# A change to a kernel

A Trainium2 kernel in raw Bass. Each change is traced through the code before it is run; then its result is given, and at the end why.

## The inputs

From the reference program:

~~~python
D_MODEL = 2048
BATCH = 1
SEQ = 256
DEPTH = 1
HEAD_DIM = 128
DIL_GROUPS = ((128, 1), (512, 4), (2048, 16))
HEADS_PER_DIL_GROUP = 4
N_HEADS_A = HEADS_PER_DIL_GROUP * len(DIL_GROUPS)
N_HEADS_B = 4
WIDTH_A = N_HEADS_A * HEAD_DIM
WIDTH_B = N_HEADS_B * HEAD_DIM
A_OUT = HEADS_PER_DIL_GROUP * HEAD_DIM
D_IN = 3 * WIDTH_A + 3 * WIDTH_B + 2 * D_MODEL
D_FF = 5632
CONV_WIDTH = 3
PLE_DIM = 256
BLOCK = 128
RMS_EPS = 1e-6
ALIBI_MAX = 8.0
DEPTH_2 = 2
CTX_LEN = 256
GRID_W = 64
EPS = 1e-6
POOL_WINDOWS = (2, 4, 8, 16)
POOL_W = D_MODEL // 2
POOL_GROUP = POOL_W // len(POOL_WINDOWS)
CONV_W = D_MODEL // 2
CONV_K = 3
EVEN_IN = 2 * POOL_W + 4 * CONV_W
HG_DK = 128
HG_HEADS = D_MODEL // HG_DK
HG_DV = D_MODEL // HG_HEADS
HG_K = HG_HEADS * HG_DK
HG_V = HG_HEADS * HG_DV
ODD_IN = 3 * HG_K + 2 * HG_V
CHUNK = 64
N_EVEN = (DEPTH_2 + 1) // 2
N_ODD = DEPTH_2 // 2
_drawn_inputs = setup_inputs
def setup_inputs(seed=0):
    out = dict(first_inputs(seed))
    for name, value in second_inputs(seed + 1).items():
        if name != "x":
            out[name + "_2"] = value
    return out
def setup_inputs(seed=0):
    import zlib
    import numpy as np
    out = dict(_drawn_inputs(seed))
    spreads = {}
    factors = {'conv_b': 6.645,
     'ctx_2': 4.322,
     'c_ctx_2': 5.385,
     'ada_b_2': 5.484,
     'post_g_2': 4.877,
     'ev_pool_scale_2': 5.483,
     'ev_conv_b_2': 33.071,
     'od_onorm_g_2': 7.424,
     'lb_logits_2': 4.428}
    for name, (base, spread) in spreads.items():
        noise = np.random.default_rng([zlib.crc32(name.encode()), seed]).standard_normal(out[name].shape)
        drawn = base * np.exp(spread * noise) if base else spread * noise
        out[name] = __import__('jax').numpy.asarray(drawn.astype(out[name].dtype))
    for name, factor in factors.items():
        out[name] = (out[name] * factor).astype(out[name].dtype)
    return out
~~~

## The kernel

This version passes the check below. Parts that the changes do not touch are left out, as marked.

~~~python
import numpy as np
import concourse.bass as bass
from concourse import mybir
F32 = mybir.dt.float32
F32R = mybir.dt.float32r
BF16 = mybir.dt.bfloat16
I32 = mybir.dt.int32
ALU = mybir.AluOpType
ACT = mybir.ActivationFunctionType
AX = mybir.AxisListType
D = 2048
T = 256
NT = D // 128
# ... lines 14 to 37 left out
class Chunk:
    pass
class Step:
    pass
class Group:
# ... lines 43 to 49 stand in the diff
        self.n_lo = {"dve": 0, "pool": 0}
    def stream(self, src, kt, cols, split, wide):
        ch = Chunk()
        ch.src, ch.kt, ch.cols, ch.i = src, kt, cols, None
        ch.c, ch.rate = len(self.chunks), self.rate
        ch.slot, ch.landed = ch.c % RING, 16 * (ch.c // RING + 1)
        ch.wide = wide
        ch.muls, ch.sums, ch.outs, ch.turns, ch.loads = [], [], [], [], []
        if split:
            ch.i = len(self.splits)
# ... lines 60 to 62 left out
            self.splits.append(ch)
            at = self.splits[ch.i - AHEAD].c if ch.i >= AHEAD else 0
# ... lines 65 to 67 left out
        ch.n = self.products
        self.chunks.append(ch)
        return ch
    def group(self, name, W, c0, cols, K, N, tm=False, raw=False, wide=False, part=None):
        kt = min(K, 1024 // cols)
        first = part is None or part[0] == 0
        G = Group()
        G.cols, G.K, G.kt, G.N, G.tm, G.raw, G.wide, G.first = cols, K, kt, N, tm, raw, wide, first
        G.j0, G.j1 = part or (0, K // kt)
        if first:
            G.s = self.sets % 2
            self.sets += 1
            G.use = self.uses[G.s]
            self.uses[G.s] += 1
        else:
            old = self.by[name[:-1]]
            G.s, G.use = old.s, old.use
        G.freed, G.base = G.use + 1, 2 * G.s
        G.halves, G.early = range(0), ()
        G.chunks = []
        for j in range(G.j0, G.j1):
            rows = W[j * kt * 128:(j + 1) * kt * 128, c0:c0 + cols]
            G.chunks.append(self.stream(rows.rearrange("(k p) c -> p k c", p=128), kt, cols, not raw, N > T))
        G.done = G.chunks[-1].n
        self.by[name] = G
        return G
    def modulate(self, W):
        steps = [(l, pair, n) for l in range(2) for pair in range(6) for n in range(16)]
        muls = []
        for i, (l, pair, n) in enumerate(steps):
# ... lines 98 to 100 left out
            x.src = W[l][n * 128:(n + 1) * 128, pair * 1024:(pair + 1) * 1024]
            x.vectors = 2 if l == 0 or pair < 4 else 1
            steps[i] = x
            muls += [(x, v) for v in range(x.vectors)]
        self.steps = steps
# ... lines 106 to 111 stand in the diff
                    break
                due -= 1
                m += 1
                ch.muls.append((x, v, m))
                x.count, x.c = m, ch.c
                if x.n == 15 and v == x.vectors - 1:
# ... lines 118 to 120 left out
                    if x.pair == 5:
                        out = max(ch.c, 0 if x.l else self.by["down0"].chunks[0].c) + 2 * lag
# ... lines 123 to 133 left out
def schedule(A):
    p = Plan()
    p.rate = 0.55
    for g in range(12):
        p.group(f"in{g}", A["w_in"], g * 512, 512, NT, T, tm=g in (6, 7, 8, 11))
    p.rate = 0.55
    for g in range(8):
        p.group(f"gate{g}", A["w_in"], 6144 + g * 512, 512, NT, T, tm=True)
    p.pool_every, p.rate = 3, 0.0
    for g in range(4):
        p.group(f"ba{g}", A["w_ba"], g * 512, 512, 4, T, tm=True)
# ... lines 145 to 151 stand in the diff
            p.group(f"up{2 * g + half}", A["w_up"], half * DFF + g * 256, 256, NT, T, wide=True)
    p.rate = 0.75
    for g in range(4):
        p.group(f"down{g}", A["w_down"], g * 512, 512, NF, T, tm=True)
    p.rate = 0.0
    for g in range(4):
        p.group(f"ple{g}", A["w_ple_in"], g * 512, 512, 2, T, tm=True, raw=True)
    for g in range(4):
        p.group(f"pg{g}", A["w_ple_gate"], g * 512, 512, NT, T, tm=True)
    W = A["ev_w_in"]
    p.rate = 1.75
    for j in range(4):
        G = p.group(f"av{j}", W, 256 * j, 256, NT, 2 * T)
        if j == 0:
            G.halves, G.early = range(3), ((0, 1), (1, 1))
        p.group(f"bx{j}", W, 2048 + 256 * j, 256, NT, 2 * T)
        p.group(f"pw{j}", A["ev_pool_w"][j], 0, 256, 2, 2 * T)
        p.group(f"bc{j}", W, 4096 + 256 * j, 256, NT, 2 * T)
        p.group(f"bb_{j}", W, 3072 + 256 * j, 256, NT, 2 * T)
        p.group(f"bg{j}", W, 5120 + 256 * j, 256, NT, 2 * T)
        p.group(f"ag{j}", W, 1024 + 256 * j, 256, NT, 2 * T)
    p.rate = 0.0
    for g in range(4):
        G = p.group(f"ev{g}", A["ev_w_out"], g * 512, 512, NT, 2 * T, tm=True)
        G.base = 4 * (1 - g % 2)
        if g == 3:
            G.halves, G.early = range(5, 8), (0, 1)
    p.rate = 0.0
    W = A["od_w_in"]
    for j in range(8):
        p.group(f"q{j}", W, 6144 + 256 * j, 256, NT, T)
        if j == 0:
            p.group(f"g{j}", W, 8192 + 256 * j, 256, NT, T)
        p.group(f"v{j}", W, 4096 + 256 * j, 256, NT, 2 * T, tm=True)
        p.group(f"zf{j}", W, 256 * j, 256, NT, 2 * T)
        if j > 0:
            p.group(f"g{j}", W, 8192 + 256 * j, 256, NT, T)
        p.group(f"zb{j}", W, 2048 + 256 * j, 256, NT, 2 * T)
    W = A["od_w_out"]
    for g in range(2):
        p.group(f"o{g}", W, g * 512, 512, NT, T, tm=True, part=(0, 7))
# ... lines 193 to 199 stand in the diff
        p.places.setdefault(ch.place, []).append(ch)
    return p
class Norm:
    def __init__(self, m, row, at, blocks, parts):
        S = m.S
        self.blocks, self.parts = blocks, parts
        self.ss = m.SN[:, at:at + blocks * parts].rearrange("p (b j) -> p b j", b=blocks)
        self.rs = m.SN[:, at + blocks * parts:at + blocks * (parts + 1)]
        self.s_sq, self.s_sum = S(row + "_sq"), S(row + "_sum")
        self.s_root, self.s_rs = S(row + "_root"), S(row + "_rs")
        self.n_sq, self.n = m.norms.get(row, (0, 0))
        m.norms[row] = (self.n_sq + blocks * parts, self.n + 1)
class Split:
    def __init__(self, m, row, hi, lo, n):
        S = m.S
        self.hi, self.lo, self.n = hi, lo, n
        self.s_h, self.s_l = S(row + "_h"), S(row + "_l")
        self.n_l = m.rows.get(row, 0)
        m.rows[row] = self.n_l + n
class Turned(Split):
    def __init__(self, m, row, hi, lo, scaled, hn, t, both=None, third=7):
        super().__init__(m, row, hi, lo, NT)
        self.both = both
        S = m.S
# ... lines 224 to 227 left out
        m.turns[row] = (self.n_p + NT, self.n_n + 4 * scaled)
# ... lines 229 to 236 left out
class Memory:
    def __init__(self, nc, A):
        self.nc, self.A = nc, A
        self.sems, self.norms, self.rows, self.turns, self.whole = {}, {}, {}, {}, {}
        S = self.S = self.sem
        self.base = (nc.sbuf_base + 31) // 32 * 32
        self.plan = schedule(A)
        self.PS = [nc.alloc_psum_tensor(f"ps{i}", [128, 512], F32) for i in range(8)]
# ... lines 245 to 256 left out
        self.ji = self.sb("ji", [128, 2, 512], BF16, at)
# ... lines 258 to 263 left out
        self.G = self.sb("G", [128, 128], F32, at + 0.75)
        self.Sv = self.sb("S", [128, 32], F32, at + 1.25)
# ... lines 266 to 277 left out
        self.H = self.sb("H", [128, 2, D], F32, at)
# ... lines 279 to 283 left out
        Uh, Ul = self.halves("U", NT, T, F)
        self.na = Norm(self, "norm", 0, 2, 4)
        self.xt = self.sb("xt", [128, NT, T], F32, F + 80)
# ... lines 287 to 289 left out
        self.U = Split(self, "half", cut(Uh), cut(Ul), NT)
# ... lines 291 to 305 left out
        YBh, YBl = self.halves("YB", 4, T, F + 8)
        self.YA = Split(self, "half", cut(YAh), cut(YAl), 4)
        self.YB = Split(self, "half", cut(YBh), cut(YBl), 4)
        self.MIXh, self.MIXl = self.halves("MIX", NT, T, F + 32)
        self.mt1 = self.sb("mt1", [128, 2, 512], F32, F + 120)
        self.mt2 = self.sb("mt2", [128, 2, 512], F32, F + 124)
# ... lines 312 to 318 stand in the diff
                        self.sb("hnb", [128, 2, 2, 512], F32, F + 104), None, lambda k: V[:, :, k, :])
        self.ACh, self.ACl = self.halves("AC", NF, T, F + 32)
        self.cg = self.sb("cg", [128, 2, T], F32, F + 120)
        self.cv = self.sb("cv", [128, 2, T], F32, F + 122)
        self.us = [self.sb(f"us{i}", [128, 2, T], F32, F + 124 + 2 * i) for i in range(2)]
# ... lines 324 to 326 left out
        self.nc_ = Norm(self, "norm", 0, 2, 4)
        self.PF = self.sb("PF", [128, 2, T], F32, F + 120)
        self.E = self.sb("E", [128, 2, D], F32, F + 96)
        self.HCh, self.HCl = self.halves("HC", NT, 2 * T, F + 32)
        self.XG = Turned(self, "half", cut(self.HCh, 0, T), cut(self.HCl, 0, T), False, None, None, third=6)
# ... lines 332 to 334 left out
        self.ne = Norm(self, "normc", 10, 2, 4)
        self.XC = Turned(self, "half", cut(self.HCh, T, 2 * T), cut(self.HCl, T, 2 * T), True,
                         self.sb("hne", [128, 2, 2, 512], F32, F), self.ring("te", F + 8), third=6)
        self.nd = Norm(self, "norm", 20, 2, 4)
        self.X0 = Turned(self, "half", cut(self.HCh, 0, T), cut(self.HCl, 0, T), True,
                         self.sb("hnd", [128, 2, 2, 512], F32, F + 12), self.ring("td", F + 20), third=6)
        N = 2 * T
        self.CC = self.sb("CC", [128, NT, N], F32, F + 96)
# ... lines 343 to 352 left out
        self.XO = Split(self, "half", cut(self.HCh), cut(self.HCl), NT)
# ... lines 354 to 356 left out
        self.nf = Norm(self, "norm", 0, 2, 4)
        self.nfc = Norm(self, "normc", 10, 2, 4)
        self.ng = Norm(self, "norm", 20, 2, 4)
        self.nh = Norm(self, "norm", 0, 2, 4)
        hn, t = self.sb("hnf", [128, 2, 2, 512], F32, F + 16), self.ring("tf", F + 24)
        self.X1 = Turned(self, "half", cut(self.HCh, 0, T), cut(self.HCl, 0, T), True, hn, t)
        self.X1c = Turned(self, "half", cut(self.HCh, T, N), cut(self.HCl, T, N), True, hn, t)
# ... lines 364 to 374 left out
        self.OH, self.OL = self.halves("O", NT, T, F + 96)
        self.KD = self.hB[:, :, :].rearrange("p h (a b) -> p h a b", a=4)
        self.BL = [self.hB[:, h, 0:T].rearrange("p (n c) -> p n c", c=64) for h in range(2)]
        self.rst = self.cst[:, CB["rst"]:CB["rst"] + 512]
        self.Y1 = self.sb("Y1", [128, 2, D], F32, F + 32)
        self.GT1 = self.sb("GT1", [128, 128], F32, F + 27)
        scratch = nc.dram_tensor("gains", (128, 128), F32)
# ... lines 382 to 388 stand in the diff
        return self.sems[name]
    def sb(self, name, shape, dt, kb):
        return self.nc.alloc_sbuf_tensor_at(name, shape, dt, offset=self.base + int(round(kb * 1024)))
    def halves(self, name, n, width, kb):
# ... lines 393 to 412 left out
class Engine:
    def __init__(self, m, e):
        self.m, self.S, self.e, self.plan = m, m.S, e, m.plan
# ... lines 416 to 426 left out
    def chunks(self, name, prep=None, ahead=0, upto=None):
        G = self.plan.by[name]
        for j, ch in enumerate(G.chunks[:upto]):
            if prep is not None:
                prep.upto(min((G.j0 + j + 1) * G.kt - 1 + ahead, G.K - 1))
            self.upto(ch.c)
            self.pump()
            if self.serial and G.N == 512:
                self.pump()
            self.modulate(ch)
        return G
    def upto(self, c):
        if c > self.made:
            self.made = c
            self.splits(c)
    def early(self, name):
        self.upto(self.plan.by[name].chunks[0].c)
    def modulate(self, ch):
        pass
def sync(m, e):
    S, plan = m.S, m.plan
    x = m.A["x"].rearrange("(b p) d -> p b d", p=128)
    for ch in plan.chunks:
        if ch.c >= RING:
            old = plan.chunks[ch.c - RING]
            if old.i is None:
                e.wait_ge(S("mm"), old.n)
# ... lines 454 to 457 left out
        if ch.c in H_AT:
            j = H_AT.index(ch.c)
            e.dma_start(m.H[:, :, 512 * j:512 * j + 512], x[:, :, 512 * j:512 * j + 512]).then_inc(S(f"x{j}"), 16)
        for st in ch.loads:
            if st.i >= ADA_SLOTS:
                e.wait_ge(S("ada_mul"), plan.steps[st.i - ADA_SLOTS].count)
# ... lines 464 to 470 stand in the diff
class Pool(Engine):
    def splits(self, c):
        m, S, e = self.m, self.S, self.e
        for ch in self.plan.places.get(c, ()):
# ... lines 475 to 479 left out
def gpsimd(m, e):
    S, A, plan = m.S, m.A, m.plan
    P = Pool(m, e)
    G = plan.by["in5"]
    e.wait_ge(S(f"set{G.s}"), G.freed)
    e.dma_start(m.bias[:, :, :, :], A["bias"].rearrange("p (a b c) -> p a b c", a=3, b=2)).then_inc(S("ld_bias"), 16)
    e.wait_ge(S("mm"), plan.by["gate5"].done)
    for g in range(6, 8):
        G = P.chunks(f"gate{g}")
# ... lines 489 to 491 left out
    e.wait_ge(S("mm"), G.done)
    e.dma_start(m.gb_b[:, :], A["g_mix_post"].to_broadcast([128, D])).then_inc(S("ld_gb"), 16)
    for g in range(4):
        P.chunks(f"ba{g}")
        G = P.chunks(f"bb{g}")
        e.wait_ge(S(f"set{G.s}"), G.freed)
        e.tensor_tensor(m.mt1[:, :, :], m.mt1[:, :, :], m.mt2[:, :, :], ALU.add).then_inc(S("mix_sum"), 1)
    e.wait_ge(S("mm"), plan.by[f"up{2 * NUP - 1}"].done)
# ... lines 500 to 502 left out
    G = plan.by["ple3"]
    e.wait_ge(S(f"set{G.s}"), G.freed)
# ... lines 505 to 508 left out
    e.wait_ge(S("mm"), plan.by["av0"].done)
# ... lines 510 to 513 left out
    e.wait_ge(S("mm"), plan.by["ag3"].done)
    e.wait_ge(S("cc"), 8)
    e.dma_start(m.CX2[:, :, :], ctx).then_inc(S("ld_cx"), 16)
    e.wait_ge(S("mm"), plan.by["ev0"].done)
# ... lines 518 to 525 left out
    e.wait_ge(S("mm"), plan.by["zb7"].done)
    e.dma_start(m.gb_i[:, :], m.gain_row(1, 0).to_broadcast([128, D])).then_inc(S("ld_gb"), 16)
class Operand:
# ... lines 529 to 533 left out
    def begin(self):
        if self.turn is not None:
            for k in range(3):
                self.turn(k)
# ... lines 538 to 545 left out
class Tensor(Engine):
    halfway = False
    def splits(self, c):
        pass
    def group(self, name, X, late=None, begun=True):
        m, S, e = self.m, self.S, self.e
        G = self.plan.by[name]
# ... lines 553 to 569 left out
        def products(j, ws, blocks, wait=True):
            for k in range(G.kt):
# ... lines 572 to 576 left out
                for t in range(1 if G.raw else 2 if G.wide else 3):
                    for i in blocks:
                        i, half = i if isinstance(i, tuple) else (i, None)
# ... lines 580 to 595 left out
                        mm = e.matmul(o, a, b, start=first and t == 0, stop=last, skip_group_check=True)
            return mm
        held = {}
        for j, ch in enumerate(G.chunks):
# ... lines 600 to 603 left out
            if j in G.halves:
                if not held:
                    for x in G.halves:
                        held[x] = weights(G.chunks[x])
                        mm = products(x, held[x], first, begun)
                    mm.then_inc(S("early"), 1)
# ... lines 610 to 612 left out
                mm = products(j, held[j], second)
            else:
                self.pump()
                mm = products(j, weights(ch), blocks)
            mm.then_inc(S("mm"), 1)
            self.modulate(ch)
    def modulate(self, ch):
        m, S, e = self.m, self.S, self.e
        for l, pair, vectors, count in ch.sums:
# ... lines 622 to 625 left out
            for i in range(2):
                for v in range(vectors):
                    r, at = 64 * i + 32 * v, 23 - 2 * (2 * pair + i) - v
                    mm = e.matmul(m.PS[6 + l][r:r + 24, :], m.one[:, at:at + 24], m.acc[v][:, 512 * i:512 * i + 512],
                                  start=pair == 0, stop=pair == 5, skip_group_check=True)
            mm.then_inc(S("ada_sum"), 1)
# ... lines 632 to 634 left out
        m, S, e = self.m, self.S, self.e
# ... lines 636 to 639 left out
    def turn(self, X, k, ready=None):
        m, S, e = self.m, self.S, self.e
        if k % 4 == 0:
            if X.scaled:
                e.wait_ge(X.s_n, X.n_n + k // 4 + 1)
            else:
                e.wait_ge(S("res"), 8 * RESIDUAL["c"] + 2 * (k // 4) + 2)
# ... lines 647 to 665 left out
        m, S, e = self.m, self.S, self.e
# ... lines 667 to 675 left out
        m, S, e = self.m, self.S, self.e
        e.wait_ge(S("mods"), l + 1)
        e.transpose(m.PS[(4, 6)[l]][:, 0:128], m.G[:, :], m.ident).then_inc(S("gt"), 1)
    def attention_a(self):
        m, S, e = self.m, self.S, self.e
        G, G2 = self.plan.by["in8"], self.plan.by["in7"]
        for n in range(8):
# ... lines 683 to 688 left out
            e.wait_ge(S(f"set{G.s}"), G.freed)
            e.wait_ge(S(f"set{G2.s}"), G2.freed)
# ... lines 691 to 713 left out
    def attention_b(self):
        m, S, e = self.m, self.S, self.e
        tri = m.cst[:, CB["tri"]:CB["tri"] + 128]
        B = m.PS[7]
        G, G2 = self.plan.by["in11"], self.plan.by["in10"]
        for h in range(4):
            for _ in range(2 + (h > 0)):
                yield
            e.wait_ge(S(f"set{G.s}"), G.freed)
            e.wait_ge(S(f"set{G2.s}"), G2.freed)
# ... lines 724 to 744 left out
    def direction(self, j, d):
        m, S, e = self.m, self.S, self.e
        n = 2 * j + d
        PS = m.PS
# ... lines 749 to 764 left out
        def states(h):
# ... lines 766 to 768 left out
            e.wait_ge(S(f"set{G.s}"), G.freed)
# ... lines 770 to 811 left out
        m, S, e = self.m, self.S, self.e
# ... lines 813 to 820 left out
def tensor(m, e):
    S, plan = m.S, m.plan
    P = Tensor(m, e)
# ... lines 824 to 833 left out
    P.beside = [scales()]
    for g in range(9):
        P.group(f"in{g}", X)
    P.beside = [P.attention_a()]
# ... lines 838 to 853 left out
    P.beside = [mix()]
# ... lines 855 to 877 left out
    P.beside = [context()]
# ... lines 879 to 883 left out
    e.wait_ge(m.XC.s_l, m.XC.n_l + NT)
# ... lines 885 to 896 left out
    P.serial = True
    XQ = P.turned(m.X1)
    works, reads = [], []
    for j in range(8):
        P.group(f"q{j}", XQ)
        if j == 0:
            first = []
            def begin():
                for _ in range(4):
                    yield
                P.gains(1)
                yield
                yield
                yield
                first.append(P.turned(m.X1c))
                yield
# ... lines 913 to 935 left out
        P.group(name, X, late=14)
class Halver:
    def __init__(self, X, high, low=None, start=None):
        self.X, self.high, self.low, self.start, self.at, self.begun = X, high, low, start, 0, 0
    def begin(self, k):
        while self.start is not None and self.begun <= min(k, self.X.n - 1):
            self.start(self.begun)
            self.begun += 1
    def upto(self, k):
        while self.at <= min(k, self.X.n - 1):
            self.begin(self.at + 4)
            (self.low or self.high)(self.at)
            self.at += 1
class Scalar(Engine):
    def __init__(self, m, e):
        super().__init__(m, e)
        self.squares, self.place, self.done = 0, [None, None], {}
    def splits(self, c):
        m, S, e = self.m, self.S, self.e
        for ch in self.plan.places.get(c, ()):
            n = ch.kt * ch.cols
            e.wait_ge(S(f"raw{ch.slot}"), ch.landed)
            if ch.i >= SPLIT:
                e.wait_ge(S("mm"), self.plan.splits[ch.i - SPLIT].n)
            e.activation(m.whi[ch.i % SPLIT][:, 0:n], m.raw[ch.slot][:, 0:n], ACT.Copy).then_inc(S("hi"), 1)
    def modulate(self, ch):
        m, S, e = self.m, self.S, self.e
# ... lines 963 to 967 left out
    def square(self, nm, b, j, src, junk):
        e, x = self.e, self.squares % 2
        if self.place[x] is not None:
            e.wait_ge(*self.place[x])
        e.activation(junk[:, x, :], src, ACT.Square, accum_out=nm.ss[:, b, j:j + 1]).then_inc(nm.s_sq, 1)
        self.done[nm.s_sq.name] = self.done.get(nm.s_sq.name, 0) + 1
        self.place[x] = (nm.s_sq, self.done[nm.s_sq.name])
        self.squares += 1
    def root(self, nm):
        m, e = self.m, self.e
        e.wait_ge(nm.s_sum, nm.n + 1)
        e.activation(nm.rs, nm.rs, ACT.Sqrt, scale=1.0 / D, bias=m.eps).then_inc(nm.s_root, 1)
# ... lines 980 to 1001 left out
        m, S, e = self.m, self.S, self.e
# ... lines 1003 to 1008 left out
    def plain(self, G, dst, scale):
        m, S, e = self.m, self.S, self.e
        e.wait_ge(S("mm"), G.done)
        for i in range(2):
            a = e.activation(dst(i), m.PS[G.base + i][:, :], ACT.Copy, scale=scale(i))
        a.then_inc(S(f"set{G.s}"), 1)
    def rows(self, G, norms, g, Y, junk):
        m, S, e = self.m, self.S, self.e
        e.wait_ge(S("mm"), G.done)
        blocks = [(nm, b) for nm in norms for b in range(nm.blocks)]
        for i, (nm, b) in enumerate(blocks):
            self.square(nm, b, g, m.PS[G.base + i][:, :], junk)
        for b in range(len(blocks) if g < 3 else 0):
            a = e.activation(Y[:, b, 512 * g:512 * g + 512], m.PS[G.base + b][:, :], ACT.Copy)
# ... lines 1023 to 1029 stand in the diff
        m, S, e = self.m, self.S, self.e
        e.wait_ge(S("gt"), l + 1)
        e.activation(GT[:, :], m.PS[(4, 6)[l]][:, 0:128], ACT.Copy).then_inc(S("gt_c"), 1)
    def attention_a(self):
        m, S, e = self.m, self.S, self.e
        st, Sx, PT = m.SM, m.Sx, m.PT
        for n in range(8):
            h, q = divmod(n, 2)
# ... lines 1038 to 1061 left out
        m, S, e = self.m, self.S, self.e
# ... lines 1063 to 1082 left out
    def pooling(self, j):
        m, S, e = self.m, self.S, self.e
# ... lines 1085 to 1087 left out
        if j:
            e.wait_ge(S("mm"), self.plan.by[f"pw{j - 1}"].done)
        e.activation(m.PLh[:, :, :], m.PL[1 - j % 2][:, :, :], ACT.Copy).then_inc(S("pl_h"), 1)
        yield
    def direction(self, j, d):
        m, S, e = self.m, self.S, self.e
        n = 2 * j + d
        G = self.plan.by[f"zb{j}" if d else f"zf{j}"]
        e.wait_ge(S(f"set{G.s}"), G.freed)
# ... lines 1097 to 1126 left out
        m, S, e = self.m, self.S, self.e
# ... lines 1128 to 1148 left out
def scalar(m, e):
    S, plan, PS = m.S, m.plan, m.PS
    P = Scalar(m, e)
# ... lines 1152 to 1177 left out
    P.beside = [squares()]
    rs = lambda i: m.na.rs[:, i:i + 1]
    for g in range(12):
        G = P.chunks(f"in{g}", U, 3)
# ... lines 1182 to 1188 left out
        elif g == 11:
            P.plain(G, lambda i: m.vb[:, i, :], rs)
# ... lines 1191 to 1193 left out
    for g in range(8):
        G = P.chunks(f"gate{g}")
        if g == 7:
            P.finish()
            P.late(m.YA, cut(m.qa), lambda k: [(S("aa_y"), 8)]).upto(3)
        P.plain(G, lambda b, g=g: m.gt[:, b, 512 * g:512 * g + 512], rs)
    P.late(m.YB, cut(m.qb), lambda k: [(S("ab_y"), 4)]).upto(3)
    e.wait_ge(S(f"set{G.s}"), G.freed)
# ... lines 1202 to 1211 left out
    for g in range(4):
        P.early(f"ba{g}")
        for i in (g, g + 4):
            x = m.gt[:, :, 512 * i:512 * i + 512]
            e.activation(x, x, ACT.Sigmoid).then_inc(S("gt_sig"), 1)
        P.chunks(f"ba{g}")
        if g:
# ... lines 1219 to 1234 stand in the diff
        buf = (m.cg, m.cv)[half]
        e.wait_ge(S(f"set{G.s}"), G.freed)
        if g:
            e.wait_ge(S("pr_l"), g)
        for i in range(2):
            x = half * NF + 2 * g + i
            a = e.activation(buf[:, i, :], m.us[half][:, i, :], ACT.Identity, scale=m.v("cw", 176 + x),
# ... lines 1242 to 1244 left out
        if half == 0:
# ... lines 1246 to 1253 left out
    for n in range(2 * NUP):
        G = P.chunks(f"up{n}", V, 1)
        P.early(f"up{n + 1}" if n + 1 < 2 * NUP else "down0")
        e.wait_ge(S("mm"), G.done)
        if n > 1:
            e.wait_ge(S("up_t"), n - 1)
        for i in range(2):
            a = e.activation(m.us[n % 2][:, i, :], PS[G.base + i][:, T:2 * T], ACT.Copy)
# ... lines 1262 to 1264 left out
        G = P.chunks(f"down{g}")
# ... lines 1266 to 1301 left out
    P.beside = [context()]
    for g in range(4):
        G = P.chunks(f"pg{g}", XG, 2)
        e.wait_ge(S("mm"), G.done)
        if g == 0:
            e.wait_ge(S("res"), 8 * RESIDUAL["c"] + 8)
# ... lines 1308 to 1320 left out
    for j in range(4):
        G = P.chunks(f"av{j}", X0, 2)
        e.wait_ge(S("mm"), G.done)
# ... lines 1324 to 1333 left out
        G = P.chunks(f"bx{j}")
        e.wait_ge(S("mm"), G.done)
        if j:
            e.wait_ge(S("cc"), 2 * j)
        for i in range(2):
            a = e.activation(m.T1[:, i, :], PS[G.base + i][:, :], ACT.Copy)
# ... lines 1340 to 1342 left out
        G = P.chunks(f"bc{j}")
        e.wait_ge(S(f"set{G.s}"), G.freed)
# ... lines 1345 to 1351 left out
        for i, name in enumerate(("bg", "ag")):
            G = P.chunks(f"{name}{j}")
            if j == 3 and i == 1:
                XO = P.late(m.XO, cut(m.CC), lambda k, n=G.done: [(S("mm"), n), (S("cc"), 7 if k < 2 else 8)])
                XO.upto(1)
            e.wait_ge(S("mm"), G.done)
            if i:
                e.wait_ge(S("cc"), 2 * j + 1)
            for x in range(2):
                a = e.activation(m.T1[:, x, :], PS[G.base + x][:, :], ACT.Sigmoid)
            a.then_inc(S("sg"), 1)
    for g in range(3):
        G = P.chunks(f"ev{g}", XO, 3)
        if g == 0:
# ... lines 1366 to 1372 stand in the diff
    for n in range(8):
        P.again(m.ng, "f", m.H, m.ji, n)
    P.root(m.ng)
    e.wait_ge(S("mm"), G.done)
    for b in range(2):
        P.square(m.nfc, b, 3, PS[G.base + 2 + b][:, :], m.ji)
    P.serial = True
# ... lines 1380 to 1382 left out
    X1.upto(2)
    for ch in G.chunks[6:]:
        P.upto(ch.c)
    P.root(m.nfc)
    def rest():
        for n in range(8):
            P.again(m.nh, "fc", m.CX2, m.ji, n)
# ... lines 1390 to 1392 left out
        P.root(m.nh)
        P.gains(1, m.GT1)
        yield
    def queries(j):
        G = P.chunks(f"q{j}", X1, 2)
        e.wait_ge(S("mm"), G.done)
        if j:
            e.wait_ge(S("qd"), 2 * j)
        e.activation(m.hQ[:, :, :], PS[G.base][:, :], ACT.Copy).then_inc(S(f"set{G.s}"), 1)
    def gates(j):
        G = P.chunks(f"g{j}", X1, 2)
# ... lines 1404 to 1406 left out
        e.wait_ge(S("mm"), G.done)
        if j:
            e.wait_ge(S("ol"), j)
        e.activation(m.hG[:, :, :], PS[G.base][:, :], ACT.Sigmoid).then_inc(S("gs"), 1)
    def forget(j, d):
        n = 2 * j + d
        G = P.chunks(f"zb{j}" if d else f"zf{j}", X1c, 2)
        P.finish(*works)
        e.wait_ge(S("mm"), G.done)
# ... lines 1416 to 1418 left out
        for i in range(2):
            e.activation(m.hC[:, i, :], PS[G.base + i][:, :], ACT.Sigmoid, scale=-1.0)
            a = e.activation(m.hA[:, i, :], PS[G.base + i][:, :], ACT.Sigmoid)
        a.then_inc(S(f"set{G.s}"), 1)
    works, reads = [], []
    for j in range(8):
# ... lines 1425 to 1428 left out
        G = P.chunks(f"v{j}", X1c, 2)
        P.finish(*works)
        e.wait_ge(S("mm"), G.done)
        if j:
            e.wait_ge(S("om"), 4 * j)
        for i in range(2):
            a = e.activation(m.hV[:, 2 * i:2 * i + 2, :], PS[G.base + i][:, :], ACT.Copy)
# ... lines 1436 to 1439 left out
        P.beside += works
        if j:
            gates(j)
        forget(j, 1)
# ... lines 1444 to 1459 stand in the diff
        m, S, e = self.m, self.S, self.e
        for ch in self.plan.places.get(c, ()):
            if ch.lane == "dve":
                n = ch.kt * ch.cols
# ... lines 1464 to 1466 left out
    def modulate(self, ch):
        m, S, e = self.m, self.S, self.e
        for x, v, n in ch.muls:
# ... lines 1470 to 1478 left out
            else:
                e.wait_ge(S("ada_mul"), n - x.vectors)
                t = e.scalar_tensor_tensor(m.acc[v][:, :], w, c, m.acc[v][:, :], ALU.mult, ALU.add)
# ... lines 1482 to 1485 left out
        m, S, e = self.m, self.S, self.e
# ... lines 1487 to 1497 left out
    def pooling(self, j):
        m, S, e = self.m, self.S, self.e
        G = self.plan.by[f"av{j}"]
# ... lines 1501 to 1510 left out
        def columns(i):
            src, dst, k = (1 + i) % 2, i % 2, 1 << i
            rows = slice(0, 4 if j < 2 else 1)
# ... lines 1514 to 1521 left out
        e.wait_ge(S(f"set{G.s}"), G.freed)
# ... lines 1523 to 1558 left out
        m, S, e = self.m, self.S, self.e
# ... lines 1560 to 1571 left out
    def total(self, nm):
        e = self.e
        e.wait_ge(nm.s_sq, nm.n_sq + nm.blocks * nm.parts)
        e.tensor_reduce(nm.rs, nm.ss, AX.X, ALU.add).then_inc(nm.s_sum, 1)
    def invert(self, nm):
        e = self.e
        e.wait_ge(nm.s_root, nm.n + 1)
        e.reciprocal(nm.rs, nm.rs).then_inc(nm.s_rs, 1)
        e.wait_ge(nm.s_rs, nm.n + 1)
    def turned(self, X, src=None, rs=None, coef=None, shift=None):
# ... lines 1582 to 1592 left out
        def low(k):
            e.wait_ge(X.s_h, X.n_l + k + 1)
            if X.t is not None and k % 2:
                e.tensor_scalar(X.t[k % 3][:, :], X.bank(m, k), coef(k), shift(k), ALU.mult,
                                ALU.add).then_inc(X.s_t, 1)
# ... lines 1598 to 1607 left out
    def gain(self, G, g, Y, gb, blocks):
        S, e = self.S, self.e
        for b in range(blocks):
# ... lines 1611 to 1613 left out
            else:
                e.wait_ge(S(f"set{G.s}"), G.freed)
            y = Y[:, b, 512 * g:512 * g + 512]
            self.n_yg += 1
            e.tensor_tensor(y, y, gb(b)[:, 512 * g:512 * g + 512], ALU.mult).then_inc(S("yg"), 1)
    def final(self, G, nm, Y, gb):
        m, S, e = self.m, self.S, self.e
        for b in range(nm.blocks):
            if b == nm.blocks - 1:
                self.total(nm)
            else:
                e.wait_ge(nm.s_sq, nm.n_sq + 3 * nm.blocks + b + 1)
            t = e.tensor_tensor(Y[:, b, 1536:2048], m.PS[G.base + b][:, :], gb(b)[:, 1536:2048], ALU.mult)
        t.then_inc(S(f"set{G.s}"), 1)
        self.freed = (S(f"set{G.s}"), G.freed)
# ... lines 1629 to 1634 left out
    def residual(self, name, Y, H, rs, n):
        S, e = self.S, self.e
        j, b = divmod(n, 2)
        c = slice(512 * j, 512 * j + 512)
        e.scalar_tensor_tensor(H[:, b, c], Y[:, b, c], rs[:, b:b + 1], H[:, b, c], ALU.mult,
                               ALU.add).then_inc(S("res"), 1)
    def bounds(self):
        m, S, e = self.m, self.S, self.e
# ... lines 1643 to 1660 left out
        e.tensor_tensor(lb, L[0], L[1], ALU.add).then_inc(S("lb_add"), 1)
        e.wait_ge(S("lb_add"), 1)
        e.tensor_tensor(x, lb, L[2], ALU.add).then_inc(S("lb_add"), 1)
# ... lines 1664 to 1668 left out
        e.tensor_scalar(om, lb, -1.0, 1.0, ALU.mult, ALU.add).then_inc(S("lb"), 1)
    def attention_a(self):
        m, S, e = self.m, self.S, self.e
# ... lines 1672 to 1700 left out
    def attention_b(self):
        m, S, e = self.m, self.S, self.e
        Z, E, R = m.Z, m.Eb, m.Rb
        ms = m.cst[:, CB["ms"]:CB["ms"] + 384]
        for h in range(4):
# ... lines 1706 to 1713 left out
            e.scalar_tensor_tensor(R[:, :], Z[:, :], 0.0, E[:, :], ALU.max, ALU.add).then_inc(S("ab_p"), 1)
# ... lines 1715 to 1731 left out
    def direction(self, j, d):
        m, S, e = self.m, self.S, self.e
        n = 2 * j + d
        A, B, C = m.hA, m.hB, m.hC
# ... lines 1736 to 1757 left out
        e.tensor_tensor(w, m.TS[:, :, 1:2], m.TS[:, :, 2:3], ALU.add).then_inc(S("dl"), 1)
# ... lines 1759 to 1767 left out
        G = self.plan.by[f"q{j}"]
        e.wait_ge(S(f"set{G.s}"), G.freed)
# ... lines 1770 to 1773 left out
        def states(h):
# ... lines 1775 to 1787 left out
            e.tensor_tensor(m.ST[:, h, 1, :], m.ds(h, 1), m.ST[:, h, 0, :], ALU.add).then_inc(S("stp"), 1)
# ... lines 1789 to 1797 left out
    def readout(self, j):
        m, S, e = self.m, self.S, self.e
        e.wait_ge(S("rq"), j + 1)
        e.tensor_scalar(m.SM[:, 4:8], m.SM[:, 0:4], 1.0 / 128, EPS, ALU.mult, ALU.add).then_inc(S("rm"), 1)
# ... lines 1802 to 1807 left out
        G = self.plan.by[f"g{j}"]
        e.wait_ge(S(f"set{G.s}"), G.freed)
# ... lines 1810 to 1817 left out
def vector(m, e):
    S, plan, PS = m.S, m.plan, m.PS
    P = Vector(m, e)
# ... lines 1821 to 1836 left out
    def scaled(G, dst, scale):
        e.wait_ge(S("mm"), G.done)
# ... lines 1839 to 1859 left out
    P.beside = [scales()]
    for g in range(12):
        G = P.chunks(f"in{g}", U, 3)
# ... lines 1863 to 1880 left out
        G = P.chunks(f"gate{g}")
    P.finish()
    P.late(m.YA, cut(m.qa)).upto(3)
    e.wait_ge(S("mm"), G.done)
    P.late(m.YB, cut(m.qb)).upto(3)
# ... lines 1886 to 1896 left out
    for g in range(4):
        G = P.chunks(f"ba{g}")
        e.wait_ge(S("mm"), G.done)
# ... lines 1900 to 1902 left out
        for b in range(2):
            t = e.tensor_tensor(m.mt1[:, b, :], PS[G.base + b][:, :], m.gt[:, b, 512 * g:512 * g + 512], ALU.mult)
# ... lines 1905 to 1907 left out
        G2 = P.chunks(f"bb{g}")
        e.wait_ge(S("mm"), G2.done)
        for b in range(2):
            t = e.tensor_tensor(m.mt2[:, b, :], PS[G2.base + b][:, :], m.gt[:, b, D + 512 * g:D + 512 * g + 512],
# ... lines 1912 to 1917 stand in the diff
            P.gain(G, g, Y, gb, blocks)
        else:
            P.final(G, nm, Y, gb)
        return G
    def residuals(name, Y, H, rs):
        e.wait_ge(S("yg"), P.n_yg)
        e.wait_ge(*P.freed)
# ... lines 1925 to 1934 stand in the diff
    def shared(n):
        g, half = divmod(n, 2)
        buf = (m.cg, m.cv)[half]
        e.wait_ge(S("up_a"), n + 1)
        for d in (1, 2):
            for i in range(2):
                x = half * NF + 2 * g + i
                t = e.scalar_tensor_tensor(buf[:, i, d:], m.us[half][:, i, 0:T - d], m.v("cw", (2 - d) * 88 + x),
                                           buf[:, i, d:], ALU.mult, ALU.add)
# ... lines 1944 to 1948 left out
        if half:
# ... lines 1950 to 1958 left out
    for n in range(2 * NUP):
        G = P.chunks(f"up{n}", V, 1)
        P.early(f"up{n + 1}" if n + 1 < 2 * NUP else "down0")
        e.wait_ge(S("up_l"), n + 1)
        for i in range(2):
            s = m.us[n % 2][:, i, :]
            t = e.tensor_tensor(s, PS[G.base + i][:, 0:T], s, ALU.add)
        t.then_inc(S(f"set{G.s}"), 1)
        e.wait_ge(S(f"set{G.s}"), G.freed)
# ... lines 1968 to 1996 left out
    P.beside = [context()]
    for g in range(4):
        G = P.chunks(f"pg{g}", XG, 2)
# ... lines 2000 to 2002 left out
        for b in range(2):
            if b:
                e.wait_ge(S(f"set{G.s}"), G.freed)
# ... lines 2006 to 2009 left out
            e.tensor_tensor(m.H[:, b, c], m.H[:, b, c], m.ptmp[:, b, :], ALU.add).then_inc(S("ple_h"), 1)
# ... lines 2011 to 2013 left out
    for j in range(4):
# ... lines 2015 to 2021 left out
        G = P.chunks(f"pw{j}")
        e.wait_ge(S("mm"), G.done)
# ... lines 2024 to 2029 left out
        G = P.chunks(f"bc{j}")
        e.wait_ge(S("mm"), G.done)
        e.wait_ge(S(f"set{Gx.s}"), Gx.freed)
# ... lines 2033 to 2035 left out
        e.wait_ge(S(f"set{G.s}"), G.freed)
# ... lines 2037 to 2049 left out
        G = P.chunks(f"bb_{j}")
        e.wait_ge(S("mm"), G.done)
# ... lines 2052 to 2055 left out
        for i, (name, dst, src) in enumerate((("bg", 8 + 2 * j, m.T3), ("ag", 2 * j, m.MX))):
            G = P.chunks(f"{name}{j}")
            if j == 3 and i == 1:
                XO = P.late(m.XO, cut(m.CC))
                XO.upto(1)
            e.wait_ge(S("sg"), 2 * j + i + 1)
            for x in range(2):
                t = e.tensor_tensor(m.T1[:, x, :], PS[G.base + x][:, :], m.T1[:, x, :], ALU.mult)
            t.then_inc(S(f"set{G.s}"), 1)
            e.wait_ge(S(f"set{G.s}"), G.freed)
            if i == 0:
                e.wait_ge(S(f"set{Gb.s}"), Gb.freed)
            else:
                e.wait_ge(S(f"set{Gm.s}"), Gm.freed)
# ... lines 2070 to 2074 left out
        G = P.chunks(f"ev{g}", XO, 3)
# ... lines 2076 to 2078 left out
    def final(nm, w, sem):
        for b in range(2):
            if b:
                P.total(nm)
            else:
                e.wait_ge(nm.s_sq, nm.n_sq + 7)
            t = e.tensor_tensor(m.Y0[:, 2 * w + b, 1536:2048], PS[G.base + 2 * w + b][:, :],
                                m.gb_f[:, w, 1536:2048], ALU.mult)
        t.then_inc(sem, 1)
    G = P.chunks("ev3", XO, 3, 6)
# ... lines 2089 to 2095 stand in the diff
    P.invert(m.ng)
    P.serial = True
    X1 = P.turned(m.X1, m.H, m.ng.rs, lambda k: m.coef(1, 0, 0, k), lambda k: m.shift(1, 0, k))
    X1.begin(4)
    final(m.nfc, 1, S(f"set{G.s}"))
    P.freed = (S(f"set{G.s}"), G.freed)
    X1.upto(2)
    for ch in G.chunks[6:]:
        P.upto(ch.c)
    X1c = P.turned(m.X1c, m.CX2, m.nh.rs, lambda k: m.coef(1, 0, 1, k), lambda k: m.shift(1, 1, k))
    def rest():
        for n in range(2, 8):
            P.residual("fc", m.Y0[:, 2:4, :], m.CX2, m.nfc.rs, n)
            if n in (4, 7):
                yield
        P.total(m.nh)
        P.invert(m.nh)
        X1c.begin(3)
        yield
    def gates(j):
        G = P.chunks(f"g{j}")
        if j == 0:
            P.finish()
            X1c.upto(2)
        e.wait_ge(S("gs"), j + 1)
        e.tensor_tensor(m.hG[:, :, :], PS[G.base][:, :], m.hG[:, :, :], ALU.mult).then_inc(S(f"set{G.s}"), 1)
    works, reads = [], []
    for j in range(8):
        P.chunks(f"q{j}", X1, 2)
        if j == 0:
            e.wait_ge(S("ld_cx"), 32)
            P.invert(m.nfc)
            e.wait_ge(*P.freed)
            for n in range(2):
                P.residual("fc", m.Y0[:, 2:4, :], m.CX2, m.nfc.rs, n)
# ... lines 2131 to 2138 left out
        P.beside += works
        if j:
            gates(j)
        P.chunks(f"zb{j}")
        P.finish(*works)
# ... lines 2144 to 2160 stand in the diff
        @block.sync
        def _(e):
            sync(m, e)
        @block.scalar
        def _(e):
# ... lines 2166 to 2205 left out
def kernel(**inputs):
# ... lines 2207 to 2231 left out
    A = {n: nc.dram_tensor(f"in_{n}", v.shape, mybir.dt.from_np(v.dtype), kind="ExternalInput").ap()
         for n, v in arrays.items()}
    A["out"] = nc.dram_tensor("out_0", (T, D), F32, kind="ExternalOutput").ap()
# ... lines 2235 to 2237 left out
~~~

## The check

Each version is built for the chip and then run in the instruction-level simulator with its race detector on. The run must end, and the outputs must be finite and agree with the reference within bounds. A version can fail by a data race, a semaphore race, a deadlock, NaN or inf, wrong values, a read of memory that it has not written, or a refusal by the build. The simulator fills memory that was never written with NaN and refuses most reads of bytes that still belong to an earlier tile.

## Change 1, to the kernel above

~~~diff
--- before.py
+++ after.py
@@ -43,7 +43,7 @@
     pass
 class Plan:
     def __init__(self):
-        self.chunks, self.splits, self.by = [], [], {}
+        self.chunks, self.splits, self.by, self.quiet = [], [], {}, []
         self.sets, self.uses = 0, [0, 0]
         self.rate, self.products = 0.0, 0
         self.pool_every = 0
@@ -106,6 +106,8 @@
         due, at, m = 0.0, 2 * RING, 0
         for ch in self.chunks:
             due = min(due + ch.rate, 4.0)
+            if ch in self.quiet:
+                continue
             while due >= 1 and m < len(muls) and len(ch.muls) < 2:
                 x, v = muls[m]
                 if x.n == 0 and v == 0 and ch.c < at or ch.muls and ch.muls[-1][0] is not x:
@@ -145,7 +147,10 @@
         p.group(f"bb{g}", A["w_bb"], g * 512, 512, 4, T, tm=True)
     p.pool_every, p.rate = 0, 0.6
     for g in range(4):
-        p.group(f"out{g}", A["w_out"], g * 512, 512, NT, T, tm=True)
+        G = p.group(f"out{g}", A["w_out"], g * 512, 512, NT, T, tm=True)
+        if g == 3:
+            G.halves, G.early = range(5, 8), (0,)
+            p.quiet += G.chunks[6:8]
     p.rate = 0.33
     for g in range(NUP):
         for half in range(2):
@@ -193,7 +198,9 @@
     for g in range(2):
         p.group(f"o{g}b", W, g * 512, 512, NT, T, tm=True, part=(7, 8))
     for g in range(2, 4):
-        p.group(f"o{g}", W, g * 512, 512, NT, T, tm=True)
+        G = p.group(f"o{g}", W, g * 512, 512, NT, T, tm=True)
+        if g == 3:
+            G.halves, G.early = range(5, 8), (0,)
     p.modulate(A["ada_w"])
     p.places = {}
     for ch in p.splits:
@@ -312,7 +319,7 @@
         self.Yw = self.sb("Yw", [128, 2, D], F32, F + 64)
         self.gb_b = self.sb("gb_b", [128, D], F32, F + 16)
         self.jb = self.sb("jb", [128, 2, 512], BF16, F + 112)
-        self.nb = Norm(self, "norm", 10, 2, 4)
+        self.nb = [Norm(self, ("norm", "normc")[b], 10 + 5 * b, 1, 4) for b in range(2)]
         self.nb2 = Norm(self, "norm", 20, 2, 4)
         V = self.sb("V", [128, 2, NT, T], F32R, F)
         self.V = Turned(self, "half", cut(V[:, 0, :, :]), cut(V[:, 1, :, :]), True,
@@ -382,7 +389,7 @@
         self.gains = scratch.ap()
         self.gain_rows = scratch.ap().rearrange("(a k) p -> a (k p)", k=16)
         self.gb_i = self.sb("gb_i", [128, D], F32, F + 48)
-        self.ni = Norm(self, "norm", 10, 2, 4)
+        self.ni = [Norm(self, ("norm", "normc")[b], 10 + 5 * b, 1, 4) for b in range(2)]
     def sem(self, name):
         if name not in self.sems:
             self.sems[name] = self.nc.alloc_semaphore(name)
@@ -464,7 +471,7 @@
             e.dma_start(m.raw_ada[st.slot][:, :], st.src).then_inc(S(f"raw_ada{st.slot}"), 16)
     out = m.A["out"].rearrange("(b p) d -> p b d", p=128)
     for n in range(8):
-        j, b = divmod(n, 2)
+        b, j = divmod(n, 4)
         e.wait_ge(S("res"), 8 * RESIDUAL["i"] + n + 1)
         e.dma_start(out[:, b, 512 * j:512 * j + 512], m.H[:, b, 512 * j:512 * j + 512]).then_inc(S("stored"), 16)
     e.wait_ge(S("stored"), 16 * 8)
@@ -1023,7 +1030,7 @@
             a.then_inc(S("yc") if b < len(blocks) - 1 else S(f"set{G.s}"), 1)
     def again(self, nm, name, H, junk, n):
         S, e = self.S, self.e
-        j, b = divmod(n, 2)
+        j, b = (n % 4, n // 4) if name == "b" else divmod(n, 2)
         e.wait_ge(S("res"), 8 * RESIDUAL[name] + n + 1)
         self.square(nm, b, j, H[:, b, 512 * j:512 * j + 512], junk)
     def gains(self, l, GT):
@@ -1219,16 +1226,28 @@
             mix(g - 1)
         P.chunks(f"bb{g}")
     P.beside = [last()]
-    for g in range(4):
+    for g in range(3):
         G = P.chunks(f"out{g}")
         if g == 0:
             P.warm()
             e.wait_ge(S("mix_l"), 8)
-        P.rows(G, [m.nb], g, m.Yw, m.jb)
-    P.root(m.nb)
-    for n in range(8):
+        P.rows(G, m.nb, g, m.Yw, m.jb)
+    G = P.chunks("out3", None, 0, 6)
+    e.wait_ge(S("early"), 1)
+    P.square(m.nb[0], 0, 3, PS[G.base][:, :], m.jb)
+    P.root(m.nb[0])
+    for n in range(2):
+        P.again(m.nb2, "b", m.H, m.jb, n)
+    e.wait_ge(S("mm"), G.done)
+    P.square(m.nb[1], 0, 3, PS[G.base + 1][:, :], m.jb)
+    for n in range(2, 4):
+        P.again(m.nb2, "b", m.H, m.jb, n)
+    P.root(m.nb[1])
+    P.upto(G.chunks[6].c)
+    for n in range(4, 8):
         P.again(m.nb2, "b", m.H, m.jb, n)
     P.root(m.nb2)
+    P.upto(G.chunks[7].c)
     V = P.turned(m.V, lambda k: m.v("g_ffn_pre", k))
     def shared(n, G):
         g, half = divmod(n, 2)
@@ -1366,7 +1385,7 @@
             P.warm()
         P.rows(G, [m.nf, m.nfc], g, m.Y0, m.ji)
     G = P.chunks("ev3", XO, 3, 6)
-    e.wait_ge(S("early"), 2)
+    e.wait_ge(S("early"), 3)
     for b in range(2):
         P.square(m.nf, b, 3, PS[G.base + b][:, :], m.ji)
     P.root(m.nf)
@@ -1444,16 +1463,23 @@
         works, reads = [P.direction(j, 1)], [P.readout(j)]
         P.beside += works + reads
     n = 0
-    for name in ("o0", "o1", "o0b", "o1b", "o2", "o3"):
+    for name in ("o0", "o1", "o0b", "o1b", "o2"):
         if name == "o0b":
             P.finish()
         G = P.chunks(name)
-        if name in ("o0b", "o1b", "o2", "o3"):
+        if name in ("o0b", "o1b", "o2"):
             if n == 2:
                 P.warm()
-            P.rows(G, [m.ni], n, m.Y1, m.ji)
+            P.rows(G, m.ni, n, m.Y1, m.ji)
             n += 1
-    P.root(m.ni)
+    G = P.chunks("o3")
+    for b in range(2):
+        if b:
+            e.wait_ge(S("mm"), G.done)
+        else:
+            e.wait_ge(S("early"), 4)
+        P.square(m.ni[b], 0, 3, PS[G.base + b][:, :], m.ji)
+        P.root(m.ni[b])
 class Vector(Engine):
     n_yc = n_yg = n_pool = 0
     def splits(self, c):
@@ -1912,6 +1938,24 @@
                                 ALU.mult)
         t.then_inc(S(f"set{G2.s}"), 1)
     P.beside = [last()]
+    def half(name, G, nm, b, Y, gb):
+        e.wait_ge(nm.s_sq, nm.n_sq + 4)
+        P.total(nm)
+        t = e.tensor_tensor(Y[:, b, 1536:2048], PS[G.base + b][:, :], gb[:, 1536:2048], ALU.mult)
+        if b:
+            t.then_inc(S(f"set{G.s}"), 1)
+        else:
+            t.then_inc(S("yx"), 1)
+        P.invert(nm)
+        if b:
+            e.wait_ge(S(f"set{G.s}"), G.freed)
+        else:
+            e.wait_ge(S("yg"), P.n_yg)
+            e.wait_ge(S("yx"), {"b": 1, "i": 3}[name])
+    def residue(name, Y, nm, b, j):
+        c = slice(512 * j, 512 * j + 512)
+        e.scalar_tensor_tensor(m.H[:, b, c], Y[:, b, c], nm.rs[:, 0:1], m.H[:, b, c], ALU.mult,
+                               ALU.add).then_inc(S("res"), 1)
     def rows(name, nm, g, Y, gb, blocks=2):
         G = P.chunks(name)
         if g < 3:
@@ -1925,10 +1969,14 @@
         for n in range(8):
             P.residual(name, Y, H, rs, n)
     e.wait_ge(S("ld_gb"), 16)
-    for g in range(4):
-        rows(f"out{g}", m.nb, g, m.Yw, lambda b: m.gb_b)
-    P.invert(m.nb)
-    residuals("b", m.Yw, m.H, m.nb.rs)
+    for g in range(3):
+        rows(f"out{g}", None, g, m.Yw, lambda b: m.gb_b)
+    G = P.chunks("out3", None, 0, 6)
+    for b in range(2):
+        half("b", G, m.nb[b], b, m.Yw, m.gb_b)
+        for j in range(4):
+            residue("b", m.Yw, m.nb[b], b, j)
+    P.upto(G.chunks[6].c)
     P.total(m.nb2)
     P.invert(m.nb2)
     V = P.turned(m.V, m.H, m.nb2.rs, lambda k: m.v("g_ffn_pre", k))
@@ -2089,7 +2137,7 @@
     final(m.nf, 0, S("yx"))
     P.invert(m.nf)
     e.wait_ge(S("yg"), P.n_yg)
-    e.wait_ge(S("yx"), 1)
+    e.wait_ge(S("yx"), 2)
     for n in range(8):
         P.residual("f", m.Y0, m.H, m.nf.rs, n)
     P.total(m.ng)
@@ -2144,17 +2192,20 @@
         works, reads = [P.direction(j, 1)], [P.readout(j)]
         P.beside += works + reads
     n = 0
-    for name in ("o0", "o1", "o0b", "o1b", "o2", "o3"):
+    for name in ("o0", "o1", "o0b", "o1b", "o2"):
         if name == "o0b":
             P.finish()
             e.wait_ge(S("ld_gb"), 48)
         if name in ("o0", "o1"):
             P.chunks(name)
         else:
-            rows(name, m.ni, n, m.Y1, lambda b: m.gb_i)
+            rows(name, None, n, m.Y1, lambda b: m.gb_i)
             n += 1
-    P.invert(m.ni)
-    residuals("i", m.Y1, m.H, m.ni.rs)
+    G = P.chunks("o3")
+    for b in range(2):
+        half("i", G, m.ni[b], b, m.Y1, m.gb_i)
+        for j in range(4):
+            residue("i", m.Y1, m.ni[b], b, j)
 def build(nc, A):
     m = Memory(nc, A)
     with nc.Block() as block:
~~~

### Trace

**Step 1. Hunks in order.**
- `Plan.__init__`: new list `quiet`. In the modulation loop, `if ch in self.quiet: continue`.
- `out3`: `halves = range(5, 8)`, `early = (0,)`; its chunks 6 and 7 become quiet. `o3` gets the same halves and early.
- `nb` and `ni` become pairs of one-block norms on rows "norm"/"normc", at SN columns 10 and 15.
- `sync`: the store order becomes block-major. `again`: block-major for "b".
- Scalar, out: three full groups, then `out3` with `upto=6`, `early >= 1`, squares, `P.upto(G.chunks[6].c)`, later `P.upto(G.chunks[7].c)`.
- Scalar, ev3: the early wait goes from 2 to 3. Scalar, o3: waits `early >= 4`.
- Vector: new `half` and `residue`. `out3` is taken with `upto=6`, followed by `P.upto(G.chunks[6].c)`. The ev3 `yx` wait goes from 1 to 2; the o3 path uses 3.

**Step 2. Do the `early` counts fit?** `mm.then_inc(S("early"), 1)` fires once per group that has halves. The groups in order are out3 (1), av0 (2), ev3 (3) and o3 (4). The printed waits are 1, 3 and 4, so they match. Any wait for av0 would stand in an unprinted line. `yx`: out3 block 0 gives 1, `final(m.nf, 0, S("yx"))` gives 2, o3 block 0 gives 3. The waits in `{"b": 1, "i": 3}` and `yx >= 2` agree.

**Step 3. Norm counts.** `na` takes "norm" squares 0..8. `nb[0]` then starts at `n_sq` 8 with 4 squares, and `nb2` at 12 with 8. Scalar squares `nb[0]` for g 0..2, then g 3, and only then `nb2`, so the counter climbs in that order. `half` waits `n_sq + 4` = 12. `nb[1]` sits alone on "normc" at 0..4, ahead of `ne`. Columns used are 10–14 and 15–19, with `nb2` from 20, so nothing overlaps. `rs` is one column wide and `residue` reads `nm.rs[:, 0:1]`, a per-partition scalar.

**Step 4. Does Scalar square block 0 while TensorE writes its bank?** With `early = (0,)`, block 0 of chunks 5, 6 and 7 is finished before the increment, which rides on the matmul itself. Block 1 lies in `PS[G.base + 1]`, another bank. The PSUM page makes collisions a matter of bank and quadrant, so reading `PS[G.base]` alongside is safe. Block 1 is read only after `mm >= G.done` on Scalar; Vector gets there through `s_sq` of `nb[1]`.

**Step 5. `res` order.** Vector produces b=0 j=0..3, then b=1 j=0..3. `again` uses `n % 4, n // 4` and `sync` uses `divmod(n, 4)`. At n=5 each means block 1, column group 1. For Y, `yg >= P.n_yg` covers the gained columns of both blocks, and the last column group is covered by `yx` or by `set`. Order closes.

**Step 6. Is every weight split still made?** `upto` is:

`if c > self.made: self.made = c; self.splits(c)`

and `splits(c)` visits only `self.plan.places.get(c, ())`. It does not sweep the places between the old `made` and c. A skipped chunk number therefore drops whatever is placed there, and because `made` has moved on, it cannot be recovered later.

Chunk counts: `kt = min(16, 1024 // 512)` = 2, so out3 has 8 chunks, 0..7. Calls to `upto`:
- Scalar: chunks 0..5 through `P.chunks("out3", None, 0, 6)`, then 6, then 7. All eight.
- Vector: chunks 0..5 through `P.chunks("out3", None, 0, 6)`, then `P.upto(G.chunks[6].c)`. Next come `P.total(m.nb2)`, `P.invert(m.nb2)` and `V = P.turned(...)`; after them only nested definitions precede `for n in range(2 * NUP): G = P.chunks(f"up{n}", V, 1)`. Its first chunk calls `upto` with out3 chunk 7's number plus one. Chunk 7 is never visited.

For comparison, ev3 in Vector has `for ch in G.chunks[6:]: P.upto(ch.c)`, covering both.

**Step 7. Is anything placed at chunk 7?** `at = self.splits[ch.i - AHEAD].c` puts each split at the chunk AHEAD splits earlier. out and up groups are not raw, so each of their chunks is a split. The split AHEAD after out3 chunk 7 is thus placed there, an up chunk if AHEAD is not large. The assignment of `ch.place` from `at` is unprinted, but Scalar's own `P.upto(G.chunks[7].c)` does its work through the same `places` map. Lane: `p.pool_every` is 0 from `out` on, and `gpsimd` calls no `P.chunks` for up. The lane-choosing line is left out, but "dve" is the only lane that could serve this split.

So Scalar makes the high part, and Vector never makes the matching low part.

**Step 8. Consequence.** The wide up groups run two products per weight (`2 if G.wide`), and `n_lo` counts lows per lane, so TensorE waits on a low count. Call the missed split i. Its count is met by the low of i+1, which Vector makes ahead, and TensorE then multiplies with whatever that low slot last held. That slot was written earlier, so no uninitialised read is forced. Every later wait is likewise met by the following split's low. This lasts until nothing follows: the last split, o3 chunk 7, needs the full "dve" total, and Vector ends one short. TensorE then waits for ever before the o3 products that raise `early` to 4 (block 0 of chunks 5–7 is held together). Scalar waits at `early >= 4`, Vector at `s_sq`, and `sync` at `res`. If little lookahead remains somewhere, the same shortage stops TensorE sooner.

**Step 9. Remaining places.** Skipping `modulate` for out3 chunks 6 and 7 on Scalar and Vector is covered for multiplies by `quiet`; placement of outs and turns is unprinted. Splits for chunks 6 and 7 themselves must be placed by chunk 5, which ev3 also requires with its `upto=6`. On o3 Vector and Scalar call `chunks` in full, so nothing is lost there.

**Step 10. Weighing.** The missing `upto` of out3 chunk 7 on Vector is deterministic. It yields a stale low operand first, which raises no error by itself, and then a semaphore total that never arrives. The run should not end, so the stop outranks wrong values. The remaining doubt is the unprinted lines that set place, lane and the low wait. Forecast: a deadlock.

Verdict before the run: it deadlocks (chance of passing: 10 in 100).

### Result

The version deadlocked.

~~~text
DeadlockException: Deadlock detected!
simulate(): machine quiescent with 30 timeline(s) still parked — deadlock:
  core 0 I-1357: parked on SemWait { wait: SyncWait { sync_type: semaphore, id: 118, ant_name: Some("lo_dve"), wait_mode: sem_ge_imm, wait_value: Some(467), wait_reg: None }, receive_overhead_ns: 0 }
  core 0 I-19604: parked on SemWait { wait: SyncWait { sync_type: semaphore, id: 118, ant_name: Some("lo_dve"), wait_mode: sem_ge_imm, wait_value: Some(467), wait_reg: None }, receive_overhead_ns: 29 }
  core 0 I-29727: parked on SemWait { wait: SyncWait { sync_type: semaphore, id: 142, ant_name: Some("set1"), wait_mode: sem_ge_imm, wait_value: Some(42), wait_reg: None }, receive_overhead_ns: 8 }
  core 0 I-4436: parked on SemWait { wait: SyncWait { sync_type: semaphore, id: 114, ant_name: Some("raw1"), wait_mode: sem_ge_imm, wait_value: Some(1536), wait_reg: None }, receive_overhead_ns: 4 }
  core 0 I-9086: parked on SemWait { wait: Sync
~~~

## Trying a fix

Steps 6 to 8 found it: `lo_dve` parks at 467, one low short, because Vector never calls `upto` for `out3` chunk 7. The message is cut. The call must follow `P.total(m.nb2)`: Scalar's chunk 7 call stands behind `P.root(m.nb2)`, which needs that sum.

~~~diff
--- before.py
+++ after.py
@@ -1980,4 +1980,5 @@
     P.total(m.nb2)
     P.invert(m.nb2)
+    P.upto(G.chunks[7].c)
     V = P.turned(m.V, m.H, m.nb2.rs, lambda k: m.v("g_ffn_pre", k))
     def shared(n):
~~~

Vector now visits all eight `out3` chunks, so the `lo_dve` total is complete. Standing after `P.invert(m.nb2)`, the call follows Scalar's own order of `P.root(m.nb2)` and then chunk 7, so neither waits on the other in a circle. The risk lies behind the stop: the run never reached the `ev3` and `o3` halves, and any unprinted wait on `early` for `av0` would now count one too low. A pass is likelier than not. Chance of passing: 77 in 100.

The patched version passed the check.

The pass confirms that the complete low count ends the stop and that the `ev3` and `o3` halves then agree with the reference; the patched version was not run on a chip. The patch cures the fault and gives up nothing of the change. That the low waits for Scalar's high part, on which "must follow" rests, is likely but left out. Between `P.total(m.nb2)` and `P.invert(m.nb2)` would likely serve too.

## Why change 1 failed

The rule comes from the code: `upto` executes `self.splits(c)` for the named chunk alone, so each engine has to name for itself every chunk number at which `places` holds work for it. Before the change, Vector's `rows(f"out{g}", ...)` ran `P.chunks(name)` over the whole of every out group, so no number could be skipped. A chip would hang too, likely after multiplying stale low weights: the unmet count is in the program (not run).

The trace in hindsight. The forecast was right. Step 6 decided it, and step 7 carried it to a missing low half.

Step 8 is false on where the run stops, though its last sentence allows for a sooner stop. "Every later wait is likewise met by the following split's low" fails at the last split of `down3`. Splits through it number 96+64+16+32+176+88 = 472; less five in the Pool lane (likely, one in three of the 16 ba/bb splits) that is 467, the parked value.

Four raw `ple` chunks follow, so the next split is the first `pg0` chunk, in the same slot of a ring of five (likely: `raw1` 1536 = 16·96 fits chunk 476). Its load likely waits for `lo_dve` 467 before it reuses the slot, and 467 needs that split's low. `set1` 42 matches Pool's wait for `ple3`.

"This lasts until nothing follows: the last split, o3 chunk 7" is therefore false, and "Scalar waits at `early >= 4`, Vector at `s_sq`, and `sync` at `res`" is not reached.

Step 7 rested on the left-out place and lane lines, step 8 on the left-out low wait; the message's `lo_dve` settles the lane.

To carry over. When a change cuts a chunk loop short and visits the rest by hand, list the visited chunk numbers on each engine, since a per-chunk map drops work for any number skipped. Then find where the short count can no longer be filled by a later item, such as a run of unsplit chunks that takes up the rest of the ring.
